# A change to a kernel

A Trainium2 kernel in raw Bass. Each change is traced through the code before it is run; then its result is given, and at the end why.

## The inputs

From the reference program:

~~~python
D_MODEL = 2048
BATCH = 1
SEQ = 256
DEPTH = 1
MEM_LEN = 256
MIX_W = D_MODEL
LRU_W = MIX_W // 4
LRU_BLOCKS = 4
LRU_CONV = 4
LRU_C = 8.0
ML_W = 3 * MIX_W // 8
ML_HEADS = 4
ML_DH = ML_W // ML_HEADS
ML_QKV_BLOCK = 4
ML_CONV = 4
ML_CHUNK = 128
MO_W = MIX_W - LRU_W - ML_W
MO_HEADS = 6
MO_DH = MO_W // MO_HEADS
MOBA_BLOCK = 256
MOBA_TOPK = 3
MOBA_Q_CHUNK = 16
XA_HEADS = 4
XA_DH = 128
XA_W = XA_HEADS * XA_DH
RMS_EPS = 1e-6
LN_EPS = 1e-5
NEG_INF = -1e30
SPLIT_SIZES = (LRU_W, LRU_W, ML_W, ML_W, ML_W, ML_HEADS, ML_HEADS, MO_W, MO_W, MO_W, MO_W)
IN_COLS = sum(SPLIT_SIZES)
SPLIT_POINTS = tuple(int(v) for v in np.cumsum(SPLIT_SIZES)[:-1])
DEPTH_2 = 2
GRID_W = 64
CTX_LEN = 256
N_MIXERS = 2
N_POOL_LAYERS = (DEPTH_2 + N_MIXERS - 1) // N_MIXERS
N_MLA_LAYERS = DEPTH_2 // N_MIXERS
POOL_WIDTH = D_MODEL
POOL_GROUPS = 4
POOL_GROUP_DIM = POOL_WIDTH // POOL_GROUPS
POOL_WINDOWS = (2, 4, 8, 16)
MLA_HEADS = 16
Q_LORA_RANK = 512
KV_LORA_RANK = 512
Q_BLOCK = 128
def setup_inputs(seed=0):
    out = dict(first_inputs(seed))
    for name, value in second_inputs(seed + 1).items():
        if name != "x":
            out[name + "_2"] = value
    return out
def setup_inputs(seed=0):
    import zlib
    import numpy as np
    out = dict(_drawn_inputs(seed))
    spreads = {}
    factors = {'mix_norm_g': 2.87,
     'lru_ba': 8.0,
     'lru_bx': 8.0,
     'ml_conv_b': 5.031,
     'ml_bi': 64.0,
     'ml_norm_g': 7.864,
     'xa_norm_g': 8.0,
     'mem_norm_g': 8.0,
     'ada_b_2': 3.274,
     'pool_b_grp_2': 8.0,
     'mla_q_norm_2': 3.429}
    for name, (base, spread) in spreads.items():
        noise = np.random.default_rng([zlib.crc32(name.encode()), seed]).standard_normal(out[name].shape)
        drawn = base * np.exp(spread * noise) if base else spread * noise
        out[name] = jnp.asarray(drawn.astype(out[name].dtype))
    for name, factor in factors.items():
        out[name] = (out[name] * factor).astype(out[name].dtype)
    return out
~~~

## The kernel

This version passes the check below. Parts that the changes do not touch are left out, as marked.

~~~python
from contextlib import ExitStack
import numpy as np
import concourse.bass as bass
from concourse import mybir
F32 = mybir.dt.float32
F32R = mybir.dt.float32r
ACT = mybir.ActivationFunctionType
ALU = mybir.AluOpType
AX = mybir.AxisListType
P = 128
T = 256
D = 2048
KD = D // P
GW = 512
KC = 4
# ... lines 16 to 18 left out
class Product:
    def __init__(self, name, w, chunks, groups, tiles, seqs, kind, k_groups=1, stride=GW, width=None, pack=None,
                 half=0, src="xs", dest=None, col0=0, korder=None, banks=8, first=None):
        self.name, self.w = name, w
        self.chunks = chunks
        self.groups = groups
        self.tiles = tiles
        self.seqs = seqs
        self.kind = kind
        self.stride = stride
        self.width = width or tiles * P
        self.pack = pack
        self.half = half
        self.src = src
        self.dest = dest
        self.col0 = col0
        self.korder = korder or list(range(chunks))
        self.banks = banks
        self.first = first
        self.primed = 0
        self.two_sums = kind == "sum1"
RINGS = {8: [0, 1, 2, 3, 5, 6, 7], 5: [0, 1, 2, 3, 7], 6: [0, 1, 2, 3, 6, 7], 4: [0, 1, 2, 3]}
def plan(steps):
    chunk = tile = turn = 0
    banks = 8
    count = {"dve": 0, "act": 0}
# ... lines 45 to 52 stand in the diff
        if p.banks != banks:
            turn, banks = 0, p.banks
        if p.first is not None:
            turn = p.first
        for i in range(p.groups):
# ... lines 58 to 73 stand in the diff
    ("ada_b0", 48), ("ada_b1", 48), ("pre1", 16), ("post0", 16), ("post1", 16), ("pool_b", 16), ("pool_s", 16),
    ("ml_conv_w", 24), ("ml_conv_b", 6), ("ml_g", 6), ("lru_conv_b", 4), ("lru_ba", 4), ("lru_bx", 4), ("lru_lambda", 4),
    ("q_g", 4), ("kv_g", 4),
]
# ... lines 78 to 111 left out
NB = 78
class Steps:
    def __init__(self, sem, order):
        self.sem, self.order, self.done = sem, {key: n + 1 for n, key in enumerate(order)}, 0
        self.chain = None
    def inc(self, ins, *key):
        self.done += 1
        assert self.order[key] == self.done, (key, self.order[key], self.done)
        ins.then_inc(self.sem, 1)
        if self.chain:
            self.chain.wait_ge(self.sem, self.done)
    def wait(self, eng, *key):
        eng.wait_ge(self.sem, self.order[key])
def build(nc, a, out):
# ... lines 126 to 128 left out
    mw_in, mw_out, mw_uq, mw_ukv = a["mla_w_in_2"][0], a["mla_w_out_2"][0], a["mla_w_uq_2"][0], a["mla_w_ukv_2"][0]
# ... lines 130 to 139 left out
    pgate = [Product(f"pgate{g}", pw_in, 4, 1, 4, 2, "gate2", dest=("y", 4 * g), col0=D + g * GW, banks=6) for g in range(4)]
    po = Product("po", pw_out, 4, 4, 4, 2, "gain2", src="mixed", dest=("y", 0), korder=[3, 2, 1, 0], banks=6)
    ckv = Product("ckv", mw_in, 4, 1, 4, 2, "copy2", dest=("y", 4), col0=GW, banks=6)
    kr = Product("kr", mw_in, 4, 1, 1, 2, "copy2", dest=("kr", 0), col0=2 * GW, width=64, pack="twice", banks=6)
    cq = Product("cq", mw_in, 4, 1, 4, 1, "latent1", dest=[32, 34, 36, 38], korder=[3, 2, 1, 0], banks=6)
    GATES = [48 + 2 * k for k in range(8)] + [49 + 2 * k for k in range(8)]
    mg01 = Product("mg01", mw_in, 4, 2, 4, 1, "gate1", dest=GATES[0:8], col0=1088, korder=[3, 2, 1, 0], banks=6)
    mg2 = Product("mg2", mw_in, 4, 1, 4, 1, "gate1", dest=GATES[8:12], col0=1088 + 2 * GW, banks=6)
# ... lines 148 to 156 stand in the diff
    for j in range(8):
        products += [uq[j], ukv[j]]
    products += [mo]
    plan(products)
    ada = {win_a: 1, po: 2}
    ada.update({p: 1 for p in pu})
    ada.update({p: 2 for p in pg + pgate + uq + ukv})
# ... lines 164 to 172 left out
        for key in [(p.name, i, j) for i in range(p.groups) for j in range(p.chunks)]:
# ... lines 174 to 180 left out
    with ctx:
        def sb(name, shape, dt=F32):
            return ctx.enter_context(nc.sbuf_tensor(name, shape, dt))
        def sem(name):
            return ctx.enter_context(nc.semaphore(name))
        all_steps = []
        def steps(name, order):
            st = Steps(sem(name), order)
# ... lines 189 to 194 stand in the diff
        PS = sb("operand_small", [P, KC, 2, 2 * T], F32R)
        XSF = nc.alloc_sbuf_tensor_at("scratch", [P, KD, 2, 2 * T], F32, offset=XS_AT)
        PSF = nc.alloc_sbuf_tensor_at("scratch_small", [P, KC, 2, 2 * T], F32, offset=PS_AT)
        RAW = sb("raw", [P, 2, KC, GW])
        HI = sb("w_high", [P, 2, KC, GW], F32R)
        LO = sb("w_low", [P, 2, KC, GW], F32R)
        ARAW = sb("ada_raw", [P, 2, 2, GW])
        ACC = sb("ada_acc", [P, 2, GW])
# ... lines 203 to 215 left out
        EPSLN = small[:, 61:62]
        EPSSQ = small[:, 62:63]
        PB = [ctx.enter_context(nc.psum_tensor(f"bank{i}", [P, 512], F32)) for i in range(8)]
        raw_ready = [[sem(f"raw_ready{n}{h}") for h in range(2)] for n in range(2)]
# ... lines 220 to 225 stand in the diff
        ada_link = sem("ada_link")
        strips_done, strip_columns = sem("ada_strips_done"), sem("strip_columns")
        freed = {"dve": dve_freed, "act": act_freed}
        ident_in, blocks_in, mask_in, vec_in = [sem(n + "_in") for n in ("ident", "blockmask", "mlmask", "vectors")]
        mem_in, x_in, ctx_in = [[sem(f"{n}_in{q}") for q in range(4)] for n in ("mem", "x", "ctx")]
        x_rows_in, ctx_rows_in = [[sem(f"{n}_rows_in{h}") for h in range(2)] for n in ("x", "ctx")]
        hf_ready, xh_ready, xs_ready = sem("normed"), sem("operand_high"), sem("operand_ready")
        out_done, md = sem("out_done"), sem("modulation_step")
# ... lines 234 to 239 left out
        def sp_chunk(sp, p, i, j):
# ... lines 241 to 243 left out
            for h in range(2):
# ... lines 245 to 247 left out
                src = p.w[row:row + 2 * P, cols].rearrange("(k p) n -> p k n", p=P)
                sp.dma_start(RAW[:, slot, 2 * h:2 * h + 2, 0:p.width], src).then_inc(raw_ready[slot][h], 16)
# ... lines 250 to 256 left out
        def sp_unit(sp, u):
            part, us = u % 8, u % 2
# ... lines 259 to 263 left out
            src = a["ada_w_2"][layer, 2 * part * P:2 * (part + 1) * P, GW * m:GW * (m + 1)]
            sp.dma_start(ARAW[:, us], src.rearrange("(k p) n -> p k n", p=P)).then_inc(ada_loaded[us], 16)
        def packed(p):
            if p.pack == "heads":
# ... lines 268 to 271 left out
                def rope(buf, raw):
                    if raw:
                        return buf[:, :, 0:384].rearrange("p k (a n) -> p k a n", a=2)[:, :, :, P:P + 64]
                    return buf[:, :, 2 * P:3 * P].rearrange("p k (a n) -> p k a n", a=2)
                return [nope, rope]
# ... lines 277 to 282 stand in the diff
            for h in range(2):
                act.wait_ge(raw_ready[slot][h], 16 * (c // 2 + 1))
                if c >= 2:
                    act.wait_ge(chunk_done, 2 * (c - 2) + h + 1)
                ks = slice(2 * h, 2 * h + 2)
                for view in packed(p):
                    ins = nc.scalar.activation(view(HI[:, slot, ks, :], False), view(RAW[:, slot, ks, :], True), ACT.Copy)
# ... lines 290 to 300 left out
        def wait_tile(eng, p, i, n):
            if n < p.tiles - 1:
                eng.wait_ge(tile_done, p.tile0 + n + 1 + (p.tiles - 1) * i)
            else:
                eng.wait_ge(chunk_done, 2 * (p.chunk0 + p.chunks + p.chunks * i))
        def dest_ap(p, i, n):
            if isinstance(p.dest, list):
                if p.seqs == 1:
                    return tile(p.dest[p.tiles * i + n])
                return BIG[:, p.dest[n]:p.dest[n] + 2, :].rearrange("p a t -> p (a t)")
            if isinstance(p.dest, tuple):
                where, t0 = p.dest
                if where == "pool_u":
                    return UPAD[:, n]
                if where == "kr":
                    return KRT[:, :]
                base = YT0 + 2 * (t0 + n)
                if isinstance(i, int):
                    base += 2 * p.tiles * i
                    return BIG[:, base:base + 2, :].rearrange("p a t -> p (a t)")
                return BIG[:, bass.ds(base + 2 * p.tiles * i, 2), :].rearrange("p a t -> p (a t)")
            base = p.dest + n
            if isinstance(i, int):
                return BIG[:, base + p.tiles * i, :]
            return BIG[:, bass.ds(base + p.tiles * i, 1), :].rearrange("p a t -> p (a t)")
        def act_evac(act, p, i, only=None):
            for n in range(p.tiles) if only is None else [only]:
                if p.kind == "copy1":
                    wait_tile(act, p, i, n)
                    nc.scalar.activation(dest_ap(p, i, n), PB[p.bank[i, n]][:, 0:T], ACT.Copy).then_inc(act_freed, 1)
                elif p.kind == "copy2":
                    wait_tile(act, p, i, n)
                    src = PB[p.bank[i, n]][:, :]
                    d = dest_ap(p, i, n)
                    if p.dest[0] == "pool_u":
                        if p.dest[1] < 3:
                            act.wait_ge(split_lo, splits[f"pp{p.dest[1] + 1}"] + n + 1)
# ... lines 338 to 343 stand in the diff
                    if p is pg[0]:
                        act.wait_ge(resid, pgate[3].steps0 + n + 1)
                    nc.scalar.activation(dest_ap(p, i, n), PB[p.bank[i, n]][:, :], ACT.Identity,
                                         bias=PBS[:, k:k + 1], scale=V["pool_s"][:, k:k + 1]).then_inc(act_freed, 1)
                elif p.kind == "gain2":
                    wait_tile(act, p, i, n)
                    k, d, bank = 4 * i + n, dest_ap(p, i, n), PB[p.bank[i, n]]
                    if k == 0:
                        act.wait_ge(md, GATES0)
                    for q in range(2):
                        nc.scalar.activation(d[:, q * T:(q + 1) * T], bank[:, q * T:(q + 1) * T], ACT.Copy,
                                             scale=MODS[:, 4 + q, k:k + 1])
                    if k >= 3:
                        po_dve.wait(act, "s", k - 2)
                    nc.scalar.activation(ACC2 if k == 0 else SQ2[k % 2], bank[:, :], ACT.Square).then_inc(act_freed, 1)
                elif p.kind == "gate1":
                    wait_tile(act, p, i, n)
                    nc.scalar.activation(dest_ap(p, i, n), PB[p.bank[i, n]][:, 0:T], ACT.Sigmoid).then_inc(gate_ready, 1)
                elif p.kind == "gate2":
                    wait_tile(act, p, i, n)
                    if p is pgate[2]:
                        act.wait_ge(split_lo, splits["pp0"] + 4)
                    elif p is not pgate[3]:
                        act.wait_ge(resid, p.steps0 - 4 + n + 1)
                    nc.scalar.activation(GT(p, n), PB[p.bank[i, n]][:, :], ACT.Sigmoid).then_inc(gate_ready, 1)
        def dve_evac(dve, p, i, only=None):
            for n in range(p.tiles) if only is None else [only]:
                d = dest_ap(p, i, n)
                if p.kind == "sum1":
# ... lines 373 to 378 stand in the diff
                elif p.kind == "add1":
                    wait_tile(dve, p, i, n | 1 if p.banks == 2 else n)
                    nc.vector.tensor_tensor(d, own_half(p, PB[p.bank[i, n]], n), d, ALU.add).then_inc(dve_freed, 1)
                elif p.kind == "root1":
                    wait_tile(dve, p, i, n)
                    nc.vector.tensor_tensor(d, PB[p.bank[i, n]][:, 0:T], RM if p is kv else RST[:, :], ALU.mult).then_inc(dve_freed, 1)
                elif p.kind == "latent1":
                    wait_tile(dve, p, i, n)
                    bank = PB[p.bank[i, n]]
                    nc.vector.tensor_copy(CQ_BIAS[:, n:n + 1], bank[:, T:T + 1])
                    nc.vector.tensor_tensor(d, bank[:, 0:T], RX, ALU.mult).then_inc(dve_freed, 1)
                elif p.kind == "gate2":
                    dve.wait_ge(gate_ready, p.gate0 + n + 1)
                    nc.vector.tensor_tensor(GT(p, n), GT(p, n), PB[p.bank[i, n]][:, :], ALU.mult).then_inc(dve_freed, 1)
                    dve.wait_ge(dve_freed, p.free0 + n + 1)
                    nc.vector.tensor_tensor(d, GT(p, n), d, ALU.mult).then_inc(resid, 1)
        def dve_unit(dve, u):
            part, us = u % 8, u % 2
# ... lines 397 to 457 left out
        ROW_COUNT = {0: 128, 1: 128, 2: 64}
        def turned(turn):
            return PB[TURN_BANK[turn]][:, 0:96].rearrange("p (n v m) -> p v m n", n=4, v=2)
        def act_rows(act, turn):
# ... lines 462 to 464 left out
            rows_ = ROW_COUNT[turn]
            nc.scalar.activation(ROWS[turn][0:rows_, :], PB[4][0:rows_, :], ACT.Copy).then_inc(rows_moved, 1)
        halves = lambda ap: ap.rearrange("p (s t) -> p s t", s=2)
# ... lines 468 to 471 left out
        def pool_gate_rows(pool):
            pool.wait_ge(chunk_done, 2 * (mg3.chunk0 + mg3.chunks))
            for q in range(4):
                bias = a["ada_b_2"][1:2, 2 * D + GW * q:2 * D + GW * (q + 1)]
                gain = a["post_norm_2"][1:2, GW * q:GW * (q + 1)]
                pool.dma_start(GATE_BIAS[q], halves(bias).to_broadcast([P, 2, T])).then_inc(gate_rows_in, 16)
                pool.dma_start(GATE_GAIN[q], halves(gain).to_broadcast([P, 2, T])).then_inc(gate_rows_in, 16)
        def dve_last_gates(dve, q):
            dve.wait_ge(ada_summed, sums_before(21 + q))
            if q == 0:
                dve.wait_ge(gate_rows_in, 16 * 8)
            gate_dve.inc(nc.vector.tensor_tensor(GATE[q], halves(PB[3][:, :]), GATE_BIAS[q], ALU.add), "b", q)
            gate_dve.inc(nc.vector.tensor_tensor(GATE[q], GATE[q], GATE_GAIN[q], ALU.mult), "g", q)
        def pe_rows(pe, turn):
            pe.wait_ge(rows_moved, turn + 1)
            rows_ = ROW_COUNT[turn]
# ... lines 488 to 495 left out
        def pe_block(pe, p, i, j, n, k):
# ... lines 497 to 499 left out
            hi, lo = HI[:, slot, k, n * P:(n + 1) * P], LO[:, slot, k, n * P:(n + 1) * P]
            first, last = j == 0 and k == 0, j == p.chunks - 1 and k == KC - 1
            if p.seqs == 1:
                x, out_ = (XS if p.src == "xs" else PS)[:, kk, :, p.half * T:(p.half + 1) * T], own_half(p, bank, n)
                first = first and not (p.banks == 2 and n % 2)
# ... lines 505 to 516 left out
        def pe_bank(pe, p, i, n):
            if p.bank_wait[i, n]:
                pe.wait_ge(freed[p.bank_wait[i, n][0]], p.bank_wait[i, n][1])
# ... lines 520 to 539 left out
        def pe_half(pe, p, j, seq, tiles, last):
            c = p.chunk0 + j
            for h in range(2):
                pe.wait_ge(lo_ready, 2 * c + h + 1)
                for n in tiles:
                    if seq and h == 0 and j == 0:
                        pe_bank(pe, p, 0, n)
                    for k in (2 * h, 2 * h + 1):
                        slot, kk = c % 2, p.korder[j] * KC + k
                        hi, lo = HI[:, slot, k, n * P:(n + 1) * P], LO[:, slot, k, n * P:(n + 1) * P]
# ... lines 550 to 567 left out
        rs = gates = 0
# ... lines 569 to 592 left out
        for ps in PRIMED.values():
# ... lines 594 to 633 left out
        def load_rows(eng, rows, src, h, loaded):
            eng.dma_start(rows[:, h], src[h * P:(h + 1) * P, :]).then_inc(loaded[h], 16)
# ... lines 636 to 640 left out
        def src_tiles(n, k, count=1):
# ... lines 642 to 647 left out
        def act_norm_high(act, n, first=0, last=None):
            for k in range(first, n["nk"] if last is None else last):
                act.wait_ge(hf_ready, n["hf0"] + k + 1)
                if n["shift"] is None:
                    nc.scalar.activation(n["dst"](k, 0), hf_tile(n, k), ACT.Copy).then_inc(xh_ready, 1)
                else:
                    nc.scalar.activation(n["dst"](k, 0), hf_tile(n, k), ACT.Identity, bias=n["shift"](k)).then_inc(xh_ready, 1)
        def dve_operand(dve, n, first, last):
            def low(k):
                dve.wait_ge(xh_ready, n["xh0"] + k + 1)
                hf, hi, lo = hf_tile(n, k), n["dst"](k, 0).bitcast(F32), n["dst"](k, 1)
# ... lines 659 to 688 left out
        RX, RY, RXC, RKV, RQ = tile(68), BIG[:, 76:78, :].rearrange("p a t -> p (a t)"), tile(76), \
            BIG[:, 20:22, :].rearrange("p a t -> p (a t)"), tile(22)
        own = {"pre0c": tile(76), "pre1": RX, "pre1c": RXC, "ckv": RKV[:, 0:T], "ckvc": RKV[:, T:2 * T], "cq": RQ}
# ... lines 692 to 905 left out
        def dve_log1p(dve, st, y, t, z, z2, out_):
# ... lines 907 to 916 left out
            last = "h17"
            for c in (15, 13, 11, 9, 7, 5, 3):
                st.wait(dve, last)
                last = f"h{c}"
# ... lines 921 to 1011 left out
        order = [("ml", 6), ("lru", 4), ("mo", 6), ("xo", 4), ("pp3", 4), ("pp2", 4), ("pp1", 4), ("pp0", 4), ("py3", 4), ("py2", 4), ("py1", 4), ("py0", 4)]
# ... lines 1013 to 1159 left out
        def pe_project(pe, i):
# ... lines 1161 to 1168 left out
            st.inc(pe.matmul(PB[6][:, T:T + P], UCT(i)[:, 0:P], BD(3 * i + 1), start=True, stop=True,
                             skip_group_check=True), "k", i)
# ... lines 1171 to 1197 left out
        def pe_states(pe, h):
# ... lines 1199 to 1202 left out
            for n, (t, r0, r1, off) in enumerate(segs(h)):
                w = WK(h)[:, off:off + r1 - r0]
                pe.matmul(bank[r0:r1, 256 * n:256 * n + DH], w, VTV[:, 0, DH * h:DH * (h + 1)], start=True, stop=True,
                          skip_group_check=True)
                ins = pe.matmul(bank[r0:r1, 256 * n + DH:256 * n + 193], w, ones[:, 0:1], start=True, stop=True,
                                skip_group_check=True)
# ... lines 1209 to 1623 left out
                st.inc(v.tensor_reduce(m[:, 0:2], cr_scores(h)[:, :].rearrange("p (q t) -> p q t", q=2), AX.X, ALU.max), "mx", h)
                st.inc(v.tensor_scalar(m[:, 0:2], m[:, 0:2], -scale_o, None, ALU.mult), "nm", h)
# ... lines 1626 to 1630 left out
                    st.inc(v.tensor_scalar(CL(h)[:, qt, :], CL(h)[:, qt, :], m[:, 2 + qt:3 + qt], None, ALU.mult), "nr", h, qt)
# ... lines 1632 to 1764 left out
                st.inc(v.tensor_reduce(mb_stat(h)[:, 0:2], ML(h), AX.X, ALU.max), "mx", h)
                st.inc(v.tensor_scalar(mb_stat(h)[:, 0:2], mb_stat(h)[:, 0:2], -scale_o, None, ALU.mult), "nm", h)
# ... lines 1767 to 2012 left out
        PADW = T + 16
        UPAD = flat[:, 64 * T:64 * T + 4 * 2 * PADW].rearrange("p (n s t) -> p n s t", n=4, s=2)
        p0 = 64 * T + 8 * PADW
        TA = [flat[:, p0 + m * 2 * PADW:p0 + (m + 1) * 2 * PADW].rearrange("p (s t) -> p s t", s=2) for m in range(2)]
# ... lines 2017 to 2030 left out
        def dve_pool(dve, g, n):
# ... lines 2032 to 2037 left out
            src, width = UPAD[:, n], PADW
            for d in range(g + 1):
# ... lines 2040 to 2044 left out
                src = TA[d % 2]
# ... lines 2046 to 2049 left out
            last = "el"
            if g:
# ... lines 2052 to 2054 left out
                last = "er"
# ... lines 2056 to 2071 left out
        def act_gated(act, q):
            last = pg[0] if q == 3 else pgate[0]
# ... lines 2074 to 2196 left out
        def pe_pools(pe):
            for p in pool_chain:
                ready = None
                if p in pg:
                    ready = lambda e, j, g=pg.index(p): e.wait_ge(split_lo, splits[f"pp{g}"] + 4)
# ... lines 2202 to 2239 left out
        raw_high, raw_low = sem("raw_operand_high"), sem("raw_operand_low")
        shift_high, shift_low = sem("shift_columns_high"), sem("shift_columns_low")
        def po_region(seq, n):
            return PB[po.bank[3, 2 * seq + n // 2]][:, T * (n % 2):T * (n % 2) + T]
        def pe_po_half(pe, j, h, seqs):
            c = po.chunk0 + 4 * 3 + j
            pe.wait_ge(lo_ready, 2 * c + h + 1)
            for n in range(4):
                for k in (2 * h, 2 * h + 1):
                    slot, kk = c % 2, po.korder[j] * KC + k
                    hi, lo = HI[:, slot, k, n * P:(n + 1) * P], LO[:, slot, k, n * P:(n + 1) * P]
                    x = PS[:, kk - 12] if kk >= 12 else XS[:, kk]
                    for seq in seqs:
                        first = (j, k) == (0, 0) and n % 2 == 0
# ... lines 2254 to 2274 left out
        def act_po_context(act, n):
# ... lines 2276 to 2278 left out
            nc.scalar.activation(SQLC[n], po_region(1, n), ACT.Square).then_inc(act_freed, 1)
# ... lines 2280 to 2283 left out
        def dve_po_context_sums(dve):
            for n in range(4):
                dve.wait_ge(act_freed, po.free0 + 12 + n + 1)
# ... lines 2287 to 2289 left out
        def act_shift_columns(act, k0, k1):
# ... lines 2291 to 2293 left out
            nc.scalar.activation(out_, shift, ACT.Copy).then_inc(shift_high, 1)
        def dve_shift_columns(dve, k0, k1):
            out_, shift = shift_of(k0, k1, 1)
            dve.wait_ge(shift_high, 1 if k0 >= 8 else 2)
            nc.vector.tensor_sub(out_, shift, XS[:, k0:k1, 0, T:T + 2].bitcast(F32)).then_inc(shift_low, 1)
        def act_raw_operand(act, g):
            post_dve.wait(act, "x", g)
            for k in range(4 * (3 - g), 4 * (3 - g) + 4):
                nc.scalar.activation(XS[:, k, 0, 0:T], tile(k), ACT.Copy, scale=MODS[:, 0, k:k + 1]).then_inc(raw_high, 1)
# ... lines 2303 to 2308 left out
        def dve_po_sum(dve, k):
            if k == 0:
                return
            dve.wait_ge(act_freed, po.free0 + k + 1)
# ... lines 2313 to 2323 left out
        def act_latents(act):
# ... lines 2325 to 2370 left out
            for j in range(4):
# ... lines 2372 to 2376 left out
                if j == 2:
                    act.dma_start(COS, a["cos"]).then_inc(rope_in, 16)
                    act.dma_start(SIN, a["sin"]).then_inc(rope_in, 16)
                    act.dma_start(ROT, a["rot"]).then_inc(rope_in, 16)
                if j == 1:
                    act.wait_ge(dve_freed, cq.free0 + 4)
# ... lines 2383 to 2388 left out
            for j in range(4):
# ... lines 2390 to 2392 left out
                if j == 1:
                    act.wait_ge(act_freed, ckv.free0 + 4)
# ... lines 2395 to 2409 left out
        def dve_latents(dve):
# ... lines 2411 to 2474 left out
                    st.inc(v.reciprocal(RQ, RQ), "rq")
                else:
                    dve_operand(dve, norms[("ckv", "ckvc", "cq")[j - 1]], 0, 4)
            dve_low(dve, uq[0], 0, 0)
# ... lines 2479 to 2490 stand in the diff
                for k in range(4):
                    ins = pe.matmul(PB[bank][:, c0:c0 + T], ones[:, :], BIG[:, src + k, :], start=k == 0, stop=k == 3,
                                    skip_group_check=True)
                return ins
# ... lines 2495 to 2515 left out
            for i in range(2):
                for j in range(4):
# ... lines 2518 to 2520 left out
                    if (i, j) == (0, 2):
                        po_dve.wait(pe, "sc", 3)
                        post_act.wait(pe, "rx")
                        post_pe.inc(pe.matmul(PB[5][:, T:2 * T], ones[:, :], ACC2[:, T:2 * T], start=True, stop=True,
                                              skip_group_check=True), "ryc")
# ... lines 2526 to 2540 left out
            for j in range(4):
                pe_chunk(pe, mg3, 0, j)
                if j == 1:
                    post_act.wait(pe, "rkv")
                    pe.wait_ge(rope_in, 48)
                    pe.wait_ge(act_freed, kr.free0 + 1)
                    la_pe.inc(pe.matmul(PB[5][:, 0:T], ROT, KRT[:, 0:T], start=True, stop=True), "kr")
        COS, SIN = tile(28), tile(29)
# ... lines 2549 to 2584 stand in the diff
            def scores(a, u):
                h, qt = u // 2, u % 2
                bank = PB[5 + u % 2]
# ... lines 2588 to 2599 stand in the diff
                    la_act.wait(pe, "pt", a, u - 1)
                else:
                    la_act.wait(pe, "v", a, 1)
                for kt in range(4):
                    ins = pe.transpose(PB[7][:, kt * P:(kt + 1) * P], PP[u % 2][:, kt * P:(kt + 1) * P], ident[:, :])
                la_pe.inc(ins, "t", a, u)
            def output(a, u):
                la_act.wait(pe, "pt", a, u)
                b, w = before(a, u, 1)
                if b >= 0:
                    la_dve.wait(pe, "o", b, w)
# ... lines 2611 to 2614 left out
            for j in range(10):
                products_on, a = j < 8, j - 1
                att = 0 <= a < 8
# ... lines 2618 to 2620 left out
                def product(p, n):
                    if products_on:
                        if p is ukv and n == 3 and j and j % 2 == 0:
                            gate_dve.wait(pe, "b", j // 2 - 1)
                        pe_tile(pe, p[j], n)
                product(uq, 0)
# ... lines 2627 to 2637 stand in the diff
                        for kt in range(4):
                            ins = pe.transpose(PB[6 + h][:, kt * P:(kt + 1) * P], v_of(a, h)[:, kt * P:(kt + 1) * P], ident[:, :])
                        la_pe.inc(ins, "v", a, h)
                    if a % 2:
                        pe_ada(pe, 20 + a // 2)
                beside_last(0)
                product(uq, 1)
                if att:
# ... lines 2646 to 2653 left out
                product(ukv, 1)
                if att:
                    output(a, 0)
                    scores(a, 2)
                    probs(a, 1)
                product(ukv, 2)
                beside_last(2)
                if att:
# ... lines 2662 to 2667 stand in the diff
                    probs(a, 3)
        def act_pairs(act):
            s = nc.scalar.activation
            def exponentials(a, u):
                m = AST[:, 2 * (u % 2):2 * (u % 2) + 2]
                la_dve.wait(act, "nm", a, u)
                b, w = before(a, u, 2)
                if b >= 0:
                    la_pe.wait(act, "t", b, w)
                la_act.inc(s(PP[u % 2], PB[5 + u % 2][:, :], ACT.Exp, bias=m[:, 0:1], scale=mla_scale, accum_out=m[:, 1:2]),
                           "e", a, u)
            def transposed(a, u):
                la_pe.wait(act, "t", a, u)
                b, w = before(a, u, 2)
                if b >= 0:
                    la_pe.wait(act, "o", b, w)
                la_act.inc(s(PPT[u % 2], PB[7][:, :], ACT.Copy), "pt", a, u)
            act_high(act, ukv[0], 0, 0)
            for j in range(10):
                a = j - 1
                att = 0 <= a < 8
                if j == 9:
                    act_high(act, mo, 1, 0)
                if j >= 2:
                    la_dve.wait(act, "o", j - 2, 3)
                    la_act.inc(s(XS[:, 2 * j - 4:2 * j - 2, 0, 0:T], OT, ACT.Copy), "hi", j - 2)
                if att:
                    for h in range(2):
                        la_pe.wait(act, "v", a, h)
                        if a:
                            la_pe.wait(act, "o", a - 1, 2 * h + 1)
                        la_act.inc(s(VA[h].rearrange("p k d -> p (k d)"), PB[6 + h][:, :], ACT.Copy), "v", a, h)
                if j < 8:
                    act_evac(act, uq[j], 0, 0)
                    act_evac(act, uq[j], 0, 1)
# ... lines 2703 to 2709 stand in the diff
                if att:
                    exponentials(a, 1)
                    transposed(a, 0)
                if j < 8:
                    act_evac(act, ukv[j], 0, 0)
                    act_evac(act, ukv[j], 0, 1)
                if att:
# ... lines 2717 to 2733 left out
        def dve_pairs(dve):
            v, st = nc.vector, la_dve
            def maxima(a, u):
                m = AST[:, 2 * (u % 2):2 * (u % 2) + 2]
                la_pe.wait(dve, "s", a, u)
                st.inc(v.tensor_reduce(m[:, 0:1], PB[5 + u % 2][:, :], AX.X, ALU.max), "mx", a, u)
                st.inc(v.tensor_scalar(m[:, 0:1], m[:, 0:1], -mla_scale, None, ALU.mult), "nm", a, u)
            def probs(a, u):
                m = AST[:, 2 * (u % 2):2 * (u % 2) + 2]
                la_act.wait(dve, "e", a, u)
                st.inc(v.reciprocal(m[:, 1:2], m[:, 1:2]), "rs", a, u)
                st.inc(v.tensor_scalar(PP[u % 2], PP[u % 2], m[:, 1:2], None, ALU.mult), "nr", a, u)
            def output(a, u):
                h, qt = u // 2, u % 2
# ... lines 2748 to 2753 stand in the diff
                att, on = 0 <= a < 8, j < 8
                if j >= 2:
                    output(j - 2, 3)
                    la_act.wait(dve, "hi", j - 2)
                    st.inc(v.tensor_sub(XS[:, 2 * j - 4:2 * j - 2, 1, 0:T], OT, XS[:, 2 * j - 4:2 * j - 2, 0, 0:T].bitcast(F32)),
# ... lines 2759 to 2769 stand in the diff
                if att:
                    maxima(a, 0)
                if 0 < j < 8:
                    dve_low(dve, ukv[j], 0, 0)
                if j == 8:
                    dve_low(dve, mo, 0, 1)
                if on:
                    dve_evac(dve, uq[j], 0, 2)
                if att:
                    probs(a, 0)
                if j < 8:
                    dve_low(dve, uq[j + 1] if j < 7 else mo, 0, 0)
                if j == 8:
                    dve_low(dve, mo, 0, 2)
                if att:
                    maxima(a, 1)
                if j == 1:
# ... lines 2787 to 2792 stand in the diff
                    output(a, 0)
                    maxima(a, 2)
                if on:
                    dve_unit(dve, UNITS[uq[j].name, 0, 0][1])
                if j == 8:
                    dve_low(dve, mo, 0, 3)
                if att:
# ... lines 2800 to 2810 stand in the diff
            sp_chunk(sp, uq[0], 0, 0)
            sp_chunk(sp, ukv[0], 0, 0)
            for j in range(8):
                sp_chunk(sp, uq[j + 1] if j < 7 else mo, 0, 0)
                sp_unit(sp, UNITS[uq[j].name, 0, 0][0])
                if j < 7:
                    sp_chunk(sp, ukv[j + 1], 0, 0)
# ... lines 2818 to 2822 left out
        out_ready = sem("out_ready")
# ... lines 2824 to 2834 left out
        def pe_tokens(pe, i, j):
            c = mo.chunk0 + 4 * i + j
            slot, end = c % 2, (i, j) == (3, 3)
            def part(h, n):
# ... lines 2839 to 2843 left out
                for k in (2 * h, 2 * h + 1):
# ... lines 2845 to 2847 left out
                    ins = pe.matmul(bank, x[:, 1, :], HI[:, slot, k, :], start=False, stop=j == 3 and k == 3,
                                    skip_group_check=True)
# ... lines 2850 to 2860 left out
            for h in range(2):
# ... lines 2862 to 2865 left out
                part(h, 1).then_inc(chunk_done, 1)
# ... lines 2867 to 2895 left out
        def dve_by_gates(dve, i, h):
            end_act.wait(dve, "q", i, h)
            cols = slice(GW * i, GW * (i + 1))
            nc.vector.tensor_tensor(halves(YT[:, h, cols]), halves(PB[mo.bank[i, h]][:, :]), GATE[i], ALU.mult).then_inc(dve_freed, 1)
        def dve_mo(dve):
# ... lines 2901 to 2908 left out
            for h in range(2):
# ... lines 2910 to 2914 left out
                dve.wait_ge(dve_freed, mo.free0 + 7 + h)
# ... lines 2916 to 2920 left out
        def pe_mo(pe):
            la_act.wait(pe, "hi", 7)
            la_dve.wait(pe, "lo", 7)
# ... lines 2924 to 2977 left out
def constants():
# ... lines 2979 to 2983 left out
    axis, part, f = (p % 64) // 32, (p % 32) // 16, p % 16
    ang = pos[axis, :] * freqs[f].astype(np.float32)[:, None]
    rot = np.zeros((P, P), np.float32)
    partner = np.where(part == 0, p + 16, p - 16)
    rot[partner, p] = np.where(part == 0, -1.0, 1.0)
# ... lines 2989 to 3022 left out
~~~

## The check

Each version is built for the chip and then run in the instruction-level simulator with its race detector on. The run must end, and the outputs must be finite and agree with the reference within bounds. A version can fail by a data race, a semaphore race, a deadlock, NaN or inf, wrong values, a read of memory that it has not written, or a refusal by the build. The simulator fills memory that was never written with NaN and refuses most reads of bytes that still belong to an earlier tile.

## Change 1, to the kernel above

~~~diff
--- before.py
+++ after.py
@@ -45,8 +45,9 @@
     last = {}
     for p in steps:
         p.chunk0, p.tile0 = chunk, tile
-        p.freed = "act" if p.kind in ("copy1", "copy2", "grp", "gain1", "gain2") else "dve"
-        p.free0 = count[p.freed]
+        by_act = {"copy1": range(4), "copy2": range(4), "grp": range(4), "gain1": range(4), "gain2": range(4), "keys2": (1, 3)}
+        p.freed = ["act" if n in by_act.get(p.kind, ()) else "dve" for n in range(p.tiles)]
+        p.free0, p.free_act0 = count[p.freed[0]], count["act"]
         chunk += p.chunks * p.groups
         tile += (p.tiles - 1) * p.groups
         p.bank, p.bank_wait = {}, {}
@@ -58,16 +59,16 @@
             for n in range(p.tiles):
                 if p.banks == 2:
                     bank = 2 * (i % 2) + n // 2
-                    count[p.freed] += 1
+                    count[p.freed[n]] += 1
                     p.bank[i, n], p.bank_wait[i, n] = bank, None if n % 2 else last.get(bank)
                     if n % 2:
-                        last[bank] = (p.freed, count[p.freed])
+                        last[bank] = (p.freed[n], count[p.freed[n]])
                     continue
                 bank = 2 * (i % 2) + n if p.kind == "token" else n if p.banks == 4 else RINGS[p.banks][turn % len(RINGS[p.banks])]
                 turn += 1
-                count[p.freed] += 1
+                count[p.freed[n]] += 1
                 p.bank[i, n], p.bank_wait[i, n] = bank, last.get(bank)
-                last[bank] = (p.freed, count[p.freed])
+                last[bank] = (p.freed[n], count[p.freed[n]])
     return chunk
 VECTORS = [
     ("mem_g", 16), ("mix_g", 16), ("c", 16), ("c_ctx", 16), ("lru_conv_w", 16), ("xa_g", 16), ("final_g", 16), ("pre0", 16),
@@ -148,9 +149,9 @@
     mg3 = Product("mg3", mw_in, 4, 1, 4, 1, "gate1", dest=GATES[12:16], col0=1088 + 3 * GW, banks=6, first=2)
     Q_SETS = [[44, 45, 46], [71, 72, 73]]
     KV_SETS = [[32, 34, 36, 38], [40, 67, 42, 69]]
-    uq = [Product(f"uq{j}", mw_uq, 1, 1, 3, 1, "copy1", half=1, width=384, pack="heads", col0=384 * j, dest=Q_SETS[j % 2], banks=4)
+    uq = [Product(f"uq{j}", mw_uq, 1, 1, 3, 1, "heads1", half=1, width=384, pack="heads", col0=384 * j, dest=Q_SETS[j % 2], banks=4)
           for j in range(8)]
-    ukv = [Product(f"ukv{j}", mw_ukv, 1, 1, 4, 2, "copy2", src="ps", col0=GW * j, dest=KV_SETS[j % 2], banks=4) for j in range(8)]
+    ukv = [Product(f"ukv{j}", mw_ukv, 1, 1, 4, 2, "keys2", src="ps", col0=GW * j, dest=KV_SETS[j % 2], banks=4) for j in range(8)]
     mo = Product("mo", mw_out, 4, 4, 2, 1, "token", width=GW, banks=4)
     pool_chain = [pu[3], pu[2], pg[3], pu[1], pg[2], pu[0], pg[1], pgate[3], pg[0], pgate[2], pgate[1], pgate[0], po]
     products = [kv, win_a, win_b, win_c, mixa, mixo, xq, xo] + pool_chain + [cq, mg01, mg2, ckv, kr, mg3]
@@ -189,6 +190,7 @@
             all_steps.append((name, st))
             return st
         BIG = sb("big", [P, NB, T])
+        BIGR = nc.alloc_sbuf_tensor_at("big_rounded", [P, NB, T], F32R, offset=nc.sbuf_base - NB * T * 4)
         XS_AT = nc.sbuf_base
         XS = sb("operand", [P, KD, 2, 2 * T], F32R)
         PS_AT = nc.sbuf_base
@@ -220,6 +222,7 @@
         hi_ready, lo_ready, chunk_done, tile_done = sem("hi_ready"), sem("lo_ready"), sem("chunk_done"), sem("tile_done")
         dve_freed, act_freed = sem("bank_freed_dve"), sem("bank_freed_act")
         gate_ready, resid = sem("gate_ready"), sem("residual_step")
+        heads_high = sem("heads_high")
         ada_loaded = [sem("ada_loaded0"), sem("ada_loaded1")]
         ada_summed, rows_moved, rows_turned = sem("ada_summed"), sem("ada_rows_moved"), sem("ada_rows_turned")
         gate_rows_in = sem("gate_rows_in")
@@ -277,6 +280,8 @@
             if p.pack == "twice":
                 return [lambda buf, raw, r=r: buf[:, :, 0:64] if raw else buf[:, :, 64 * r:64 * r + 64] for r in range(2)]
             return [lambda buf, raw: buf[:, :, 0:p.width]]
+        def rounded(t):
+            return BIGR[:, t:t + 2, :].rearrange("p a t -> p (a t)")
         def act_high(act, p, i, j):
             c = p.chunk0 + p.chunks * i + j
             slot = c % 2
@@ -338,6 +343,15 @@
                         src = src.rearrange("p (s t) -> p s t", s=2)
                         d = d[:, :, 8:8 + T]
                     nc.scalar.activation(d, src, ACT.Copy).then_inc(act_freed, 1)
+                elif p.kind == "heads1" and n < 2:
+                    wait_tile(act, p, i, n)
+                    nc.scalar.activation(BIGR[:, p.dest[n], :], PB[p.bank[i, n]][:, 0:T], ACT.Copy).then_inc(heads_high, 1)
+                elif p.kind == "keys2":
+                    wait_tile(act, p, i, n)
+                    if n % 2:
+                        nc.scalar.activation(dest_ap(p, i, n), PB[p.bank[i, n]][:, :], ACT.Copy).then_inc(act_freed, 1)
+                    else:
+                        nc.scalar.activation(rounded(p.dest[n]), PB[p.bank[i, n]][:, :], ACT.Copy).then_inc(heads_high, 1)
                 elif p.kind == "grp":
                     wait_tile(act, p, i, n)
                     k = p.dest[1] + n
@@ -373,6 +387,20 @@
                     wait_tile(dve, p, i, n)
                     both = PB[p.bank[i, n]][:, :].rearrange("p (s t) -> p t s", s=2)
                     nc.vector.tensor_reduce(d, both, AX.X, ALU.add).then_inc(dve_freed, 1)
+                if p.kind == "heads1":
+                    j, bank = uq.index(p), PB[p.bank[i, n]][:, 0:T]
+                    if n < 2:
+                        dve.wait_ge(heads_high, 4 * j + n + 1)
+                        nc.vector.tensor_sub(q_low(j, n), bank, BIGR[:, p.dest[n], :].bitcast(F32)).then_inc(dve_freed, 1)
+                    else:
+                        wait_tile(dve, p, i, n)
+                        nc.vector.tensor_copy(d, bank).then_inc(dve_freed, 1)
+                if p.kind == "keys2":
+                    j, h = ukv.index(p), n // 2
+                    dve.wait_ge(heads_high, 4 * j + h + 3)
+                    if j:
+                        la_pe.wait(dve, "s", j - 1, 2 * h + 1)
+                    nc.vector.tensor_sub(k_low(h), halves(PB[p.bank[i, n]][:, :]), halves(rounded(p.dest[n]).bitcast(F32))).then_inc(dve_freed, 1)
                 if p.kind == "gate1":
                     dve.wait_ge(gate_ready, p.gate0 + p.tiles * i + n + 1)
                     nc.vector.tensor_tensor(d, d, PB[p.bank[i, n]][:, 0:T], ALU.mult).then_inc(dve_freed, 1)
@@ -2479,12 +2507,11 @@
             dve_evac(dve, mg3, 0)
             dve.wait_ge(rope_in, 48)
             la_pe.wait(dve, "kr")
-            dve_rope(dve, KRT[:, 0:T], ("kr1", "kr2", "kr3"), ())
+            dve_rope(dve, KRT[:, 0:T], PB[5][:, 0:T], ("kr1", "kr2", "kr3"), ())
             la_dve.wait(dve, "kr3")
-            la_dve.inc(v.tensor_copy(KZ[1][64:128, :], KZ[0][64:128, :]), "kz", 0)
-            la_dve.inc(v.memset(KZ[1][0:64, :], 0.0), "kz", 1)
-            la_dve.wait(dve, "kz", 0)
-            la_dve.inc(v.memset(KZ[0][64:128, :], 0.0), "kz", 2)
+            la_dve.inc(v.tensor_copy(KRH, KRT), "kh")
+            la_dve.wait(dve, "kh")
+            la_dve.inc(v.tensor_sub(KRL, KRT, KRH.bitcast(F32)), "kl")
         def pe_latents(pe):
             xs = lambda n, k: pe.wait_ge(xs_ready, norms[n]["xs0"] + k)
             def sums(bank, src, c0=0):
@@ -2549,36 +2576,41 @@
         ROT = BIG[:, 31, 0:P]
         RTMP = tile(30)
         KRT = BIG[:, 76:78, :].rearrange("p a t -> p (a t)")
-        KZ = [KRT, BIG[:, 74:76, :].rearrange("p a t -> p (a t)")]
+        KRH, KRL = rounded(74), rounded(76)
+        q_low = lambda j, h: XS[:, 12 + 2 * (j % 2), h, 0:T]
+        k_low = lambda h: XS[:, 15, :, 0:T] if h == 0 else BIGR[:, 47:65:17, :]
+        q_rope = lambda j, h: XS[:, 13, h, 0:T] if j < 7 else BIGR[:, 44 + h, :]
         rope_in = sem("rope_in")
         OT = BIG[:, 65:67, :]
         VA = [BIG[:, 16 + 2 * h:18 + 2 * h, :].rearrange("p a (b d) -> p (a b) d", b=2) for h in range(2)]
         PP = [BIG[:, 20 + 2 * h:22 + 2 * h, :].rearrange("p a t -> p (a t)") for h in range(2)]
         PPT = [BIG[:, 24 + 2 * h:26 + 2 * h, :].rearrange("p a t -> p (a t)") for h in range(2)]
         mla_scale = float(192) ** -0.5
-        def order(first, early, late):
+        def order(first, *parts):
             names = list(first)
-            for j in range(1, 10):
-                names += [(n[0], j - 2) + n[1:] for n in early if j >= 2]
-                names += [(n[0], j - 1) + n[1:] for n in late if j <= 8]
+            for j in range(10):
+                for back, part in parts:
+                    if 0 <= j - back <= 7:
+                        names += [(n[0], j - back) + n[1:] for n in part]
             return names
-        la_pe = steps("latent_pe", order([("kr",)], [("o", 3)], [("rot",), ("v", 0), ("v", 1), ("s", 0), ("s", 1), ("t", 0),
-                      ("o", 0), ("s", 2), ("t", 1), ("o", 1), ("s", 3), ("t", 2), ("o", 2), ("t", 3)]))
-        la_act = steps("latent_act", order([], [("hi",)], [("v", 0), ("v", 1), ("e", 0), ("e", 1),
-                       ("pt", 0), ("e", 2), ("pt", 1), ("e", 3), ("pt", 2), ("pt", 3)]))
-        la_dve = steps("latent_dve", order([("kr1",), ("kr2",), ("kr3",), ("kz", 0), ("kz", 1), ("kz", 2)], [("o", 3), ("lo",)],
-                       [("r1",), ("r2",), ("r3",), ("mx", 0), ("nm", 0), ("rs", 0), ("nr", 0), ("mx", 1), ("nm", 1), ("rs", 1),
-                        ("nr", 1), ("o", 0), ("mx", 2), ("nm", 2), ("rs", 2), ("nr", 2), ("o", 1), ("mx", 3), ("nm", 3),
-                        ("rs", 3), ("nr", 3), ("o", 2)]))
-        def dve_rope(dve, x, names, key):
+        la_pe = steps("latent_pe", order([("kr",)], (2, [("o", 3)]),
+                      (1, [("v", 0), ("v", 1), ("s", 0), ("s", 1), ("t", 0), ("o", 0), ("s", 2), ("t", 1), ("o", 1), ("s", 3)]),
+                      (1, [("t", 2)]), (0, [("rot",)]), (1, [("o", 2), ("t", 3)])))
+        la_act = steps("latent_act", order([], (2, [("hi",)]), (1, [("v", 0), ("v", 1), ("e", 0), ("e", 1),
+                       ("pt", 0), ("e", 2), ("pt", 1), ("e", 3), ("pt", 2), ("pt", 3)])))
+        la_dve = steps("latent_dve", order([("kr1",), ("kr2",), ("kr3",), ("kh",), ("kl",)], (2, [("o", 3), ("lo",)]),
+                       (1, [("mx", 0), ("nm", 0), ("rs", 0), ("nr", 0), ("mx", 1), ("nm", 1), ("rs", 1),
+                            ("nr", 1), ("o", 0), ("mx", 2), ("nm", 2), ("rs", 2), ("nr", 2), ("o", 1), ("mx", 3), ("nm", 3),
+                            ("rs", 3), ("nr", 3), ("o", 2)]),
+                       (0, [("r1",), ("r2",), ("r3",), ("qh", 0), ("qh", 1), ("ql", 0), ("ql", 1)])))
+        def dve_rope(dve, x, turned_x, names, key):
             v, st = nc.vector, la_dve
-            st.inc(v.tensor_tensor(RTMP, PB[5][:, 0:T], SIN, ALU.mult), names[0], *key)
+            st.inc(v.tensor_tensor(RTMP, turned_x, SIN, ALU.mult), names[0], *key)
             st.inc(v.tensor_tensor(x, x, COS, ALU.mult), names[1], *key)
             st.wait(dve, names[1], *key)
             st.inc(v.tensor_tensor(x, x, RTMP, ALU.add), names[2], *key)
         q_of = lambda j: Q_SETS[j % 2]
         wide = lambda t: BIG[:, t:t + 2, :].rearrange("p a t -> p (a t)")
-        k_of = lambda j, h: wide(KV_SETS[j % 2][2 * h])
         v_of = lambda j, h: wide(KV_SETS[j % 2][2 * h + 1])
         before = lambda j, u, n: divmod(4 * j + u - n, 4)
         def pe_pairs(pe):
@@ -2588,12 +2620,21 @@
                 if u >= 2:
                     la_act.wait(pe, "e", a, u - 2)
                 elif u == 0:
-                    la_dve.wait(pe, "r3", a)
+                    la_dve.wait(pe, "ql", a, 1)
                 else:
                     la_act.wait(pe, "v", a, 0)
-                pe.matmul(bank[:, :], tile(q_of(a)[h])[:, qt * P:(qt + 1) * P], k_of(a, h), start=True, stop=False)
-                la_pe.inc(pe.matmul(bank[:, :], tile(q_of(a)[2])[:, qt * P:(qt + 1) * P], KZ[h], start=False, stop=True),
-                          "s", a, u)
+                rows_ = slice(qt * P, (qt + 1) * P)
+                q_hi, q_lo, k_hi = BIGR[:, q_of(a)[h], rows_], q_low(a, h)[:, rows_], rounded(KV_SETS[a % 2][2 * h])
+                pe.matmul(bank[:, :], q_hi, k_hi, start=True, stop=False)
+                pe.matmul(halves(bank[:, :]), q_hi, k_low(h), start=False, stop=False)
+                pe.matmul(bank[:, :], q_lo, k_hi, start=False, stop=False)
+                pe.matmul(bank[:, :], q_rope(a, h)[:, rows_], KRH, start=False, stop=False)
+                la_pe.inc(pe.matmul(bank[:, :], q_rope(a, h)[:, rows_], KRL, start=False, stop=True), "s", a, u)
+            def turn_rope(j):
+                pe.wait_ge(dve_freed, uq[j].free0 + 3)
+                if j:
+                    la_act.wait(pe, "e", j - 1, 2)
+                la_pe.inc(pe.matmul(PB[5][:, 0:T], ROT, tile(q_of(j)[2]), start=True, stop=True), "rot", j)
             def probs(a, u):
                 la_dve.wait(pe, "nr", a, u)
                 if u:
@@ -2627,11 +2668,8 @@
                 if j >= 2:
                     output(j - 2, 3)
                 if att:
-                    pe.wait_ge(act_freed, uq[a].free0 + 3)
-                    pe.wait_ge(act_freed, ukv[a].free0 + 4)
-                    if a:
-                        la_act.wait(pe, "e", a - 1, 2)
-                    la_pe.inc(pe.matmul(PB[5][:, 0:T], ROT, tile(q_of(a)[2]), start=True, stop=True), "rot", a)
+                    pe.wait_ge(dve_freed, ukv[a].free0 + 2)
+                    pe.wait_ge(act_freed, ukv[a].free_act0 + 2)
                     for h in range(2):
                         if a:
                             la_act.wait(pe, *(("e", a - 1, 3), ("pt", a - 1, 3))[h])
@@ -2662,6 +2700,8 @@
                     output(a, 1)
                     scores(a, 3)
                     probs(a, 2)
+                if products_on:
+                    turn_rope(j)
                 product(ukv, 3)
                 if att:
                     output(a, 2)
@@ -2703,7 +2743,6 @@
                 if att:
                     exponentials(a, 0)
                 if j < 8:
-                    act_evac(act, uq[j], 0, 2)
                     act_high(act, uq[j + 1] if j < 7 else mo, 0, 0)
                 if j == 8:
                     act_high(act, mo, 0, 2)
@@ -2748,6 +2787,18 @@
                 la_pe.wait(dve, "o", a, u)
                 st.inc(v.tensor_tensor(OT[:, h, qt * P:(qt + 1) * P], PB[4][:, 0:P],
                                        BIG[:, GATES[2 * a + h], qt * P:(qt + 1) * P], ALU.mult), "o", a, u)
+            def rope(j):
+                x = tile(q_of(j)[2])
+                la_pe.wait(dve, "rot", j)
+                dve_rope(dve, x, PB[5][:, 0:T], ("r1", "r2", "r3"), (j,))
+                st.wait(dve, "r3", j)
+                own = [slice(64 * h, 64 * h + 64) for h in range(2)]
+                for h in range(2):
+                    st.inc(v.tensor_copy(q_rope(j, h)[own[h], :], x[own[h], :]), "qh", j, h)
+                st.wait(dve, "qh", j, 1)
+                for h in range(2):
+                    st.inc(v.tensor_sub(q_rope(j, h)[own[1 - h], :], x[own[h], :], q_rope(j, h)[own[h], :].bitcast(F32)),
+                           "ql", j, h)
             dve_low(dve, ukv[0], 0, 0)
             for j in range(10):
                 a = j - 1
@@ -2759,11 +2810,8 @@
                            "lo", j - 2)
                 if j == 9:
                     dve_low(dve, mo, 1, 0)
-                if att:
-                    la_pe.wait(dve, "rot", a)
-                    dve_rope(dve, tile(q_of(a)[2]), ("r1", "r2", "r3"), (a,))
-                    if a % 2:
-                        dve_last_gates(dve, a // 2)
+                if att and a % 2:
+                    dve_last_gates(dve, a // 2)
                 if on:
                     dve_evac(dve, uq[j], 0, 0)
                     dve_evac(dve, uq[j], 0, 1)
@@ -2787,6 +2835,8 @@
                     dve_unit(dve, UNITS[ukv[0].name, 0, 0][0])
                     dve_unit(dve, UNITS[ukv[0].name, 0, 0][1])
                 if on:
+                    dve_evac(dve, ukv[j], 0, 0)
+                if on:
                     dve_unit(dve, UNITS[uq[j].name, 0, 0][0])
                 if att:
                     probs(a, 1)
@@ -2800,11 +2850,15 @@
                     probs(a, 2)
                     output(a, 1)
                     maxima(a, 3)
+                if on:
+                    dve_evac(dve, ukv[j], 0, 2)
                 if 0 < j < 8:
                     dve_unit(dve, UNITS[ukv[j].name, 0, 0][0])
                 if att:
                     probs(a, 3)
                     output(a, 2)
+                if on:
+                    rope(j)
                 if 0 < j < 8:
                     dve_unit(dve, UNITS[ukv[j].name, 0, 0][1])
         def sp_pairs(sp):
~~~

### Trace

1. Hunks in order.
- `plan`: `p.freed` becomes a list per tile, `free_act0` is added, and `count`/`last` are per tile.
- uq becomes "heads1" and ukv becomes "keys2".
- `BIGR` is an F32R alias of BIG; `heads_high` is a new semaphore; `rounded(t)` is a helper.
- `act_evac` and `dve_evac` gain both kinds (banks 0-3; XS 12, 14, 15; tiles 47, 64).
- KRT is split into KRH (tiles 74,75) and KRL (tiles 76,77), and the KZ zeroing goes.
- `order` and the la_pe, la_act and la_dve lists are rewritten; `dve_rope` takes its PSUM operand.
- `scores` becomes five F32R matmuls into bank 5 or 6. "rot" moves into `turn_rope(j)`, one iteration earlier.
- PE waits before the V transposes change; ACT drops uq tile 2; DVE gains `rope(j)` and evacuations of ukv 0 and 2.

2. Alias. After `sb("big")` the base is the end of BIG, so `nc.sbuf_base - NB * T * 4` is its start: 78*256*4 = 79872 bytes, a multiple of 64. Does the call move XS? If it left the base alone or set it to its own end, the result is the same value. Nothing grows.

3. Counts. uq[j] has freed = dve,dve,dve and ukv[j] = dve,act,dve,act. `products` alternates uq, ukv. DVE increments per j are uq 0,1,2, then ukv 0, then ukv 2, matching `free0+1..3` and then ukv `free0+1..2`. ACT increments ukv 1 and 3, so `free_act0 + 2` is right. uq[1] tile 0 waits for ukv[0] tile 0 on dve_freed; ukv[j] tile 1 waits for the uq[j] tile 1 dve count. Bank 3 (ukv 3) waits for the previous ukv 3 on act, and `pe_ada` follows the PE wait on `free_act0+2`. mo takes `free0` from the dve count, so `mo.free0 + 7 + h` stays consistent. Whether an unseen line reads `p.freed` or `uq.free0` is not visible.

4. heads_high. ACT gives uq 0, uq 1, ukv 0, ukv 2, four per j. Waits are `4 * j + n + 1` (j=0: 1,2; j=7: 29,30) and `4 * j + h + 3` (3,4; 31,32). All increments come from ACT in program order, each DVE wait meeting one definite increment. ACT reads the bank first and DVE only after the increment, so bank 0 sees no pair of engines at once.

5. Buffer lifetimes. q_low(j) is XS 12 or 14, columns 0:T, for j even or odd. At j=2 the rewrite of XS 12 follows DVE's `maxima(0,3)`, which waited "s",0,3. k_low has one copy per head: `la_pe.wait(dve, "s", j - 1, 2 * h + 1)` covers scores u=1 for h=0 and u=3 for h=1. q_rope is XS 13, single: `rope(j)` waits "rot",j, which stands after ("s",3) of j-1 in la_pe. For j=7 it moves to tiles 44,45, last read by scores(6,3), issued before rot 7.

6. Does the output operand collide? "hi" writes XS `2*j-4:2*j-2`: at j=8 tiles 12,13 while pair 7 uses XS 14, 15 and tiles 44,45; at j=9 tiles 14,15 after "o",7,3, past every score. No collision. uq reads columns T:2T of kk 0-3. At j=0, mg3 read XS 0:T; the DVE write follows uq0's tile_done through heads_high, and matmuls complete in order.

7. Tiles 47 and 64: GATES cover 48-63, OT 65-66, KV sets 32-39, 40-43, 67-70, Q sets 44-46 and 71-73. `47:65:17` gives 47 and 64, shape [P,2,T], fitting `halves(bank)`. GATE and YT placement is left out, so an owner there cannot be excluded from print.

8. Arithmetic. Nope: hi·hi + hi·lo + lo·hi, with only lo·lo dropped. Rope: q_rope(h) has high parts in rows 64h..64h+63 and the low parts of the same head in the other rows. KRT is packed "twice", so both row halves carry the same key. q_rope·KRH + q_rope·KRL equals (hi+lo)(KH+KL) for head h only. The masking once done by the KZ zeros is replaced exactly. All 128 rows of q_rope are written before "ql",1.

9. KRL overlays KRT: `tensor_sub(KRL, KRT, KRH...)` is elementwise with identical addresses, and two-source ops have no 2-port mode in the Trainium skill's VectorE page. It waits "kh". KRT's context half came from ACT, which DVE is behind through "kr". The PE read of KRT finished before "kr". PE sees "kl" because "ql",0,1 has a greater count.

10. Legality. Each score matmul has both operands F32R, written through F32R views by ACT or DVE. "ql" reads x and q_rope both starting at partition 64h, so the two SBUF inputs share a start quadrant; the output starts at 64(1-h). q_low and k_low subtracts take one PSUM input each. The first matmul starts the whole bank and the `halves` one accumulates over the same 512 columns.

11. Bank 5. rot j waits "e",j-1,2, the last reader of scores u=2. scores(j,0) next iteration waits "ql",j,1, past r1's read. At j=0 kr1's read precedes the DVE waits on kr2 and kr3 and then dve_freed. `x` is copied by DVE, then dve_freed, then rot, then r2: the same-engine read-after-write has a semaphore path. "r3" precedes "qh" and "qh",1 precedes "ql", each with a wait.

12. Step lists. PE at j=0 gives only rot 0; at j=1: v0 v1 s0 s1 t0 o0 s2 t1 o1 s3 t2 rot1 o2 t3; at j=8 no rot; at j=9 only o3 of 7. The new `order` yields this. la_dve ends each j with r1..ql1, where `rope(j)` stands; j=0 gives only those.

13. Cycles? DVE's ukv 0 evacuation stands before probs(a,1). PE reaches ukv 0 before `product(ukv, 1)`, which precedes output(a,0) and probs(a,1); ACT reaches it after transposed(a,0), needing only nr a,0. ukv 2: PE has it before output(a,1), and s a,3 needs only e a,1 by its printed wait. ACT's position for tile 2 is left out; before pt 3 it is safe. uq 2 on DVE stands before probs(a,0); PE's place for uq 2 is left out too, and is safe if it precedes t0. rot waits uq 2 and e a,2, both earlier; DVE needs it only in `rope(j)`.

14. k_hi and V reach PE: `dve_freed, ukv[a].free0 + 2` comes after DVE saw heads_high, so ACT's k_hi writes are covered; V comes by act_freed. No printed line shows a fault. The riskiest new access is the single XS 13 rewrite in `rope(j)`, closed by `la_pe.wait(dve, "rot", j)`. Remaining doubt is the left-out interleaving and the owners of tiles 47 and 64. The forecast is that it passes.

Verdict before the run: it passes the check (chance of passing: 77 in 100).

### Result

The version passed the check. It also gave the right result on a Trainium2 chip.

## Why change 1 passed

A near version failed with a data race:

~~~text
PsumBankConflict: PSUM bank conflict (core 0): DVE READ(bank4) and the earlier PE WRITE(bank4) both use PSUM bank 4, partitions 0-31, and nothing orders them: the earlier instruction is PE instruction #8181 and engine DVE is only synchronized with PE instructions through #8175.
Prior Instruction I-18095 :  PE Matmult wait:S[bank_freed_dve]>=131 out=[dt.float32@bank4_set+128:[[512, 128], [1, 256]]] in=[dt.float32@big_set+18688:[[19968, 128], [1, 256]], dt.float32@big_set+7936:[[19968, 128], [1, 128]]] start_tensor_calc=True stop_tensor_calc=True tile_size=(128, 128) tile_position=(0, 0)  update:S[latent_pe]++1
[cut]
~~~

From that version to this one:

~~~diff
--- before.py
+++ after.py
@@ -2596,5 +2596,5 @@
         la_pe = steps("latent_pe", order([("kr",)], (2, [("o", 3)]),
                       (1, [("v", 0), ("v", 1), ("s", 0), ("s", 1), ("t", 0), ("o", 0), ("s", 2), ("t", 1), ("o", 1), ("s", 3)]),
-                      (0, [("rot",)]), (1, [("t", 2), ("o", 2), ("t", 3)])))
+                      (1, [("t", 2)]), (0, [("rot",)]), (1, [("o", 2), ("t", 3)])))
         la_act = steps("latent_act", order([], (2, [("hi",)]), (1, [("v", 0), ("v", 1), ("e", 0), ("e", 1),
                        ("pt", 0), ("e", 2), ("pt", 1), ("e", 3), ("pt", 2), ("pt", 3)])))
@@ -2622,6 +2622,4 @@
                 elif u == 0:
                     la_dve.wait(pe, "ql", a, 1)
-                    if a:
-                        la_act.wait(pe, "e", a - 1, 2)
                 else:
                     la_act.wait(pe, "v", a, 0)
@@ -2635,6 +2633,7 @@
             def turn_rope(j):
                 pe.wait_ge(dve_freed, uq[j].free0 + 3)
-                la_pe.inc(pe.matmul(PB[4][:, P:P + T], ROT, tile(q_of(j)[2]), start=True, stop=True, skip_group_check=True),
-                          "rot", j)
+                if j:
+                    la_act.wait(pe, "e", j - 1, 2)
+                la_pe.inc(pe.matmul(PB[5][:, 0:T], ROT, tile(q_of(j)[2]), start=True, stop=True), "rot", j)
             def probs(a, u):
                 la_dve.wait(pe, "nr", a, u)
@@ -2701,8 +2700,7 @@
                     output(a, 1)
                     scores(a, 3)
+                    probs(a, 2)
                 if products_on:
                     turn_rope(j)
-                if att:
-                    probs(a, 2)
                 product(ukv, 3)
                 if att:
@@ -2793,5 +2791,5 @@
                 x = tile(q_of(j)[2])
                 la_pe.wait(dve, "rot", j)
-                dve_rope(dve, x, PB[4][:, P:P + T], ("r1", "r2", "r3"), (j,))
+                dve_rope(dve, x, PB[5][:, 0:T], ("r1", "r2", "r3"), (j,))
                 st.wait(dve, "r3", j)
                 own = [slice(64 * h, 64 * h + 64) for h in range(2)]
~~~

The change issues `rot` for pair j while pair j-1 is still in attention, so its PSUM bank must have no reader in flight. In this version `turn_rope` writes `PB[5][:, 0:T]` after `la_act.wait(pe, "e", j - 1, 2)`. That exponential is the last read of bank 5's scores u=2, because ACT itself waited for `nm`, which follows DVE's maximum. `scores(a, 3)` is in bank 6. The next `scores(a, 0)` waits for `"ql", a, 1`, which is later than DVE's `r1` read of bank 5.

The near version put `rot` in `PB[4][:, P:P + T]`. The message names that write: `bank4_set+128`, with inputs at element 18688 = 73·256, tile 73, and 7936 = 31·256, `ROT`. DVE's `output` reads `PB[4][:, 0:P]` after `o`, and nothing made PE wait for that read before `rot`. The columns are disjoint, but the Trainium skill's PSUM page makes bank × quadrant the unit of collision. The DVE read is likely `output(a, 1)`: the five matmuls of `scores(a, 3)` and then `rot` fit #8176 to #8181, which leaves #8175 as the last matmul of `output(a, 1)`. By that page the near version's two accesses would raise an error on the chip too if they overlapped in time; it was not run there.

The trace in hindsight. Step 11 decided it: it names the last reader of bank 5 before `rot` and the wait before its next writer. Step 13 has one false phrase, "needing only nr a,0": `exponentials(a, 1)` stands before ukv 0 on ACT and waits for `"nm", a, 1`, and `transposed(a, 0)` also waits for `"o"` of a-1, 2 once a ≥ 1. Those are issued earlier, so the conclusion stands. Step 14 ranked the XS 13 rewrite riskiest; the near run shows the home of `rot` was. Steps 3, 7 and 13 leaned on left-out lines: readers of `p.freed`, owners of tiles 47 and 64, places of the products. The pass settles these for the simulator's check.

To carry over. When a matmul moves earlier into another pair's work, list every engine still reading any column of its PSUM bank, and find a wait on the last such read before it and on its own reader before the bank's next write.
